# A change to a kernel

A Trainium2 kernel in raw Bass. Each change is traced through the code before it is run; then its result is given, and at the end why.

## The inputs

From the reference program:

~~~python
D_MODEL = 1024
BATCH = 1
SEQ = 512
DEPTH = 1
MIX_WIDTH = D_MODEL
N_MIXERS = 4
GROUP_WIDTH = MIX_WIDTH // N_MIXERS
HEADS_PER_GROUP = 4
HEAD_DIM = GROUP_WIDTH // HEADS_PER_GROUP
CONV_WIDTH = 31
MOBA_BLOCK = 256
MOBA_TOPK = 3
Q_CHUNK = 128
N_BUCKETS = 32
T5_MAX_DISTANCE = 128
POOL_WINDOWS = (2, 4, 8, 16)
N_POOL_GROUPS = len(POOL_WINDOWS)
POOL_GROUP_WIDTH = GROUP_WIDTH // N_POOL_GROUPS
SGU_CHUNK = 128
N_EXPERTS = 32
TOP_K = 4
D_FF = D_MODEL
SWIGLU_LIMIT = 7.0
SWIGLU_ALPHA = 1.702
EXPERT_BLOCK = 128
EPS = 1e-6
CONV_IN = 2 * GROUP_WIDTH
ATTN_IN = 3 * GROUP_WIDTH
POOL_IN = GROUP_WIDTH
SGU_IN = 2 * GROUP_WIDTH
CONV_OFF = 0
ATTN_OFF = CONV_OFF + CONV_IN
POOL_OFF = ATTN_OFF + ATTN_IN
SGU_OFF = POOL_OFF + POOL_IN
IN_WIDTH = SGU_OFF + SGU_IN
kernel_name = "hybrid_conv_moba_pool_sgu_moe"
_drawn_inputs = setup_inputs
def setup_inputs(seed: int = 0) -> dict:
    key = jax.random.key(seed)
    ks = jax.random.split(key, 28)
    f32 = jnp.float32
    def nrm(k, shape, scale):
        return jax.random.normal(k, shape, f32) * scale
    L, D, GW, H = DEPTH, D_MODEL, GROUP_WIDTH, HEADS_PER_GROUP
    return {
        'x': nrm(ks[0], (BATCH, SEQ, D), 1.0),
        'c': nrm(ks[1], (BATCH, D), 1.0),
        'w_mod': nrm(ks[2], (L, D, 6 * D), 0.5 * D ** -0.5),
        'b_mod': nrm(ks[3], (L, 6 * D), 0.02),
        'norm1_g': 1.0 + nrm(ks[4], (L, D), 0.05),
        'w_in': nrm(ks[5], (L, D, IN_WIDTH), D ** -0.5),
        'conv_w': nrm(ks[6], (L, CONV_WIDTH, GW), CONV_WIDTH ** -0.5),
        'conv_b': nrm(ks[7], (L, GW), 0.02),
        'conv_norm_g': 1.0 + nrm(ks[8], (L, GW), 0.05),
        'conv_norm_b': nrm(ks[9], (L, GW), 0.02),
        'rel_bias': nrm(ks[10], (N_BUCKETS, H), 0.3),
        'pool_w': nrm(ks[11], (L, N_POOL_GROUPS, POOL_GROUP_WIDTH, POOL_GROUP_WIDTH), POOL_GROUP_WIDTH ** -0.5),
        'pool_scale': 1.0 + nrm(ks[12], (L, GW), 0.05),
        'sgu_norm_g': 1.0 + nrm(ks[13], (L, GW), 0.05),
        'sgu_norm_b': nrm(ks[14], (L, GW), 0.02),
        'sgu_w': nrm(ks[15], (L, H, SGU_CHUNK, SGU_CHUNK), SGU_CHUNK ** -0.5),
        'sgu_b': 1.0 + nrm(ks[16], (L, H, SGU_CHUNK), 0.05),
        'mix_out_g': 1.0 + nrm(ks[17], (L, MIX_WIDTH), 0.05),
        'w_out': nrm(ks[18], (L, MIX_WIDTH, D), MIX_WIDTH ** -0.5),
        'norm2_g': 1.0 + nrm(ks[19], (L, D), 0.05),
        'router_w': nrm(ks[20], (L, D, N_EXPERTS), D ** -0.5),
        'router_b': nrm(ks[21], (L, N_EXPERTS), 0.01),
        'exp_w1': nrm(ks[22], (L, N_EXPERTS, D, 2 * D_FF), D ** -0.5),
        'exp_b1': nrm(ks[23], (L, N_EXPERTS, 2 * D_FF), 0.02),
        'exp_w2': nrm(ks[24], (L, N_EXPERTS, D_FF, D), D_FF ** -0.5),
        'exp_b2': nrm(ks[25], (L, N_EXPERTS, D), 0.02),
        'final_norm_g': 1.0 + nrm(ks[26], (D,), 0.05),
    }
def setup_inputs(seed=0):
    import zlib
    import numpy as np
    out = dict(_drawn_inputs(seed))
    spreads = {}
    factors = {'norm1_g': 2.842,
     'conv_b': 5.931,
     'conv_norm_g': 12.008,
     'conv_norm_b': 27.186,
     'pool_scale': 15.239,
     'sgu_norm_g': 31.628,
     'sgu_norm_b': 64.0,
     'sgu_b': 23.323,
     'mix_out_g': 3.122,
     'router_b': 22.847,
     'exp_b1': 8.0,
     'exp_b2': 23.769,
     'norm2_g': 2.673}
    for name, (base, spread) in spreads.items():
        noise = np.random.default_rng([zlib.crc32(name.encode()), seed]).standard_normal(out[name].shape)
        drawn = base * np.exp(spread * noise) if base else spread * noise
        out[name] = jnp.asarray(drawn.astype(out[name].dtype))
    for name, factor in factors.items():
        out[name] = (out[name] * factor).astype(out[name].dtype)
    return out
~~~

## The kernel

This version passes the check below. Parts that the changes do not touch are left out, as marked.

~~~python
import math
from contextlib import ExitStack
import numpy as np
import concourse.bass as bass
from concourse import mybir
ALU = mybir.AluOpType
# ... lines 7 to 12 stand in the diff
D, S = 1024, 512
NT = S // P
KC = D // P
GW, NH, HD = 256, 4, 64
TAPS = 31
PADT = TAPS - 1
NE, TOPK, DFF = 32, 4, 1024
LIM, ALPHA, EPS = 7.0, 1.702, 1e-6
MAXBLK = NE + S * TOPK // P
# ... lines 22 to 67 left out
def build(nc, a, consts_d, buckets_d, out_d):
    with ExitStack() as ctx:
        def sb(name, shape, dt=F32):
# ... lines 71 to 81 stand in the diff
        sguw_r = colsT[:, 5, :].rearrange("p (h j) -> p h j", h=NH)
        pc = sb("pc", [P, R_N + 2 * TAPS])
        taps = pc[:, R_N:R_N + 2 * TAPS]
        cond = sb("cond", [P, KC])
        mod = sb("mod", [P, 48])
        gs1 = sb("gs1", [P, KC])
        gs2 = sb("gs2", [P, KC])
        st = sb("st", [P, 160])
# ... lines 90 to 94 left out
        def view(kb, n):
            return arena[:, kb * 256:kb * 256 + n]
# ... lines 97 to 106 left out
        poolw = view(55, 2 * P).rearrange("p (c d) -> p c d", c=2)
        gate2 = view(56, D)
        bias_row = view(40, NDIST)[0:NH, :]
# ... lines 110 to 134 stand in the diff
        i8 = routing[:, 672:704].bitcast(U32).rearrange("p (t k) -> p t k", t=NT)
        i8f = routing[:, 704:736].rearrange("p (t k) -> p t k", t=NT)
        gk = routing[:, 736:752].rearrange("p (t k) -> p t k", t=NT)
        gsum = routing[:, 752:756]
        cnt = routing[:, 768:800]
# ... lines 140 to 150 stand in the diff
        cur_out = sb("cur_out", [P, 1], U32)
        cur_tok = sb("cur_tok", [P, 1], U32)
        cmp_be = view(0, MAXBLK * NE).rearrange("p (b e) -> p b e", b=MAXBLK)
        ps = ctx.enter_context(nc.psum_tensor("ps", [P, 8, 512], F32))
# ... lines 155 to 160 stand in the diff
        eps = cst[:, C_EPS:C_EPS + 1]
        def col(r):
            return pc[:, r:r + 1]
        l_cst, l_par, l_x, l_row, l_sgu = (sem("l_" + n) for n in ("cst", "par", "x", "row", "sgu"))
        l_w1 = [sem(f"l_w1_{k}") for k in range(KC)]
        l_w2 = [sem(f"l_w2_{c}") for c in range(4)]
        l_bt, l_x1, l_be, l_pw = (sem("l_" + n) for n in ("bt", "x1", "be", "pw"))
        l_fin = [sem(f"l_fin_{t}") for t in range(NT)]
        st_bias, st_h2, st_out = (sem("st_" + n) for n in ("bias", "h2", "out"))
        names = """e_act e_glu m_modA t_par c_par c_cond v_ss a_ss v_var a_sd v_xn t_bias c_bias v_mod0 m_mod0 c_mod t_hT a_hT
# ... lines 171 to 184 stand in the diff
        wout_r = a["w_out"].rearrange("l (c j p) n -> (l c) p j n", p=P, j=2)
        w1_r = a["exp_w1"].rearrange("l e (k p) n -> (l e) k p n", p=P)
        w2_r = a["exp_w2"].rearrange("l e (c p j) n -> (l e) c p (j n)", p=P, j=2)
        ys_r = ys_d.rearrange("(t p k) d -> t p (k d)", p=P, k=TOPK)
        out_r = out_d.rearrange("b (t p) d -> (b t) p d", p=P)
        N_PAR = 12
        def part(t):
            return slice(P * t, P * (t + 1))
# ... lines 193 to 199 left out
        def settle(eng):
            eng.wait_ge(s["v_tables"], 1)
        block = ctx.enter_context(nc.Block())
        @block.sync
        def _(sp):
# ... lines 205 to 222 left out
            for i in range(2 * KC):
# ... lines 224 to 228 left out
                else:
                    sp.dma_start(dst[:, 0, :], wmod_r[i - KC][:, 2, :]).then_inc(l_w2[i % 4], 16)
                    sp.dma_start(dst[:, 1, :], wmod_r[i - KC][:, 5, :]).then_inc(l_w2[i % 4], 16)
            for c in range(4):
                sp.wait_ge(s["g_added"], 2 * KC - 3 + c)
                sp.dma_start(w2_slots[:, c, :].rearrange("p (j n) -> p j n", j=2), wout_r[c]).then_inc(l_w2[c], 16)
            for k in range(KC):
                sp.wait_ge(s["p_proj"], NPROJ)
                sp.dma_start(w1_slots[:, k, :], w1_r[0, k]).then_inc(l_w1[k], 16)
# ... lines 238 to 257 stand in the diff
                    sp.dma_start(w2_slots[:, c, :], w2_r[e, c]).then_inc(l_w2[c], 16)
            ge0 = sp.value_load(bendi[0:1, 0:1], min_val=0, max_val=MAXBLK - 1)
            load_w1(1, ge0)
            with sp.Fori(2, NE) as e:
                ge_w1 = sp.value_load(bendi[0:1, bass.ds(e - 1, 1)], min_val=0, max_val=MAXBLK - 1)
                load_w1(e, ge_w1)
                ge_w2 = sp.value_load(bendi[0:1, bass.ds(e - 2, 1)], min_val=0, max_val=MAXBLK - 1)
                load_w2(e - 1, ge_w2)
# ... lines 266 to 280 stand in the diff
            for i, name in enumerate(("conv_norm_g", "conv_norm_b", "pool_scale", "sgu_norm_g", "sgu_norm_b")):
                pool.dma_start(lrows[:, i, :], a[name].to_broadcast([P, GW])).then_inc(l_row, 16)
            pool.dma_start(rb_sb[:], a["router_b"].to_broadcast([P, NE])).then_inc(l_row, 16)
# ... lines 284 to 299 left out
            for i in range(2 * KC):
# ... lines 301 to 303 left out
                if i % KC == 0:
                    nc.gpsimd.tensor_copy(acc12, w2_slots[:, i % 4, :]).then_inc(s["g_added"], 1)
                else:
                    pool.wait_ge(s["g_added"], i)
                    nc.gpsimd.tensor_tensor(acc12, acc12, w2_slots[:, i % 4, :], ALU.add).then_inc(s["g_added"], 1)
            pool.wait_ge(s["v_attO"], NA)
            pool.wait_ge(s["v_sguE"], 8)
# ... lines 311 to 316 stand in the diff
            pool.wait_ge(l_be, 96)
            nc.gpsimd.tensor_copy(b_bf, b_f32[0:96, :]).then_inc(s["g_bf"], 1)
            pool.wait_ge(s["g_bf"], 1)
            nc.gpsimd.tensor_tensor(b_f32[0:96, :], b_f32[0:96, :], b_bf, ALU.subtract).then_inc(s["g_bf"], 1)
            pool.wait_ge(s["g_bf"], 2)
            nc.gpsimd.tensor_copy(b_bf[32:64, :], b_f32[32:64, :]).then_inc(s["g_bf"], 1)
            nc.gpsimd.tensor_copy(b_bf[64:96, :], b_f32[64:96, :]).then_inc(s["g_bf"], 1)
            pool.wait_ge(s["g_bf"], 4)
            nc.gpsimd.tensor_tensor(b_f32[64:96, :], b_f32[64:96, :], b_bf[64:96, :], ALU.subtract).then_inc(s["g_bf"], 1)
            pool.wait_ge(s["g_bf"], 5)
            nc.gpsimd.tensor_copy(b_bf[64:96, :], b_f32[64:96, :]).then_inc(s["g_bf"], 1)
            def gather(g):
                pool.wait_ge(b_idx, g + 1)
                nc.gpsimd.tensor_copy(cur_tok[:], idx_tok[:, bass.ds(g, 1)]).then_inc(b_cur, 1)
                pool.wait_ge(b_cur, g + 1)
                pool.sem_inc(b_issued, 1)
                pool.indirect_dma_start(xg, None, h2_d, bass.IndirectOffsetOnAxis(ap=cur_tok[:], axis=0)).then_inc(b_gat, 16)
            def scatter(g):
                pool.wait_ge(b_yev, g + 2)
                nc.gpsimd.tensor_copy(cur_out[:], idx_out[:, bass.ds(g, 1)]).then_inc(b_curs, 1)
                pool.wait_ge(b_curs, g + 1)
                pool.sem_inc(b_issued, 1)
# ... lines 339 to 357 stand in the diff
            act.wait_ge(l_cst, 16)
            act.wait_ge(s["c_par"], 1)
            nc.scalar.activation(cond[:], pc[:, R_C:R_C + KC], ACT.Silu).then_inc(s["c_cond"], 1)
            act.wait_ge(l_x, 16)
            for t in range(NT):
                nc.scalar.activation(rows[:, t, :], x_sb[:, t, :], ACT.Square, accum_out=st[:, t:t + 1]).then_inc(s["a_ss"], 1)
            sq = [0]
# ... lines 365 to 373 left out
            for k in range(KC):
                act.wait_ge(s["t_hT"], k + 1)
                nc.scalar.activation(colsT[:, k, :], ps[:, k % 2, :], ACT.Identity, bias=mod[:, k:k + 1],
                                     scale=gs1[:, k:k + 1]).then_inc(s["a_hT"], 1)
            for i, (kind, n, _) in enumerate(PROJ):
# ... lines 379 to 390 left out
                if i >= 2:
                    c = i - 2
                    act.wait_ge(l_w2[c % 4], 16 * (c // 4 + 1) if c < KC else 32 * (c // 4))
                    nc.scalar.activation(w2_slots[:, c % 4, :], w2_slots[:, c % 4, :], ACT.Copy,
                                         scale=cond[:, c % KC:c % KC + 1]).then_inc(s["a_scaled"], 1)
# ... lines 396 to 399 left out
            def att_exp(i):
# ... lines 401 to 403 left out
                nc.scalar.activation(prob[:, i % 2, 0:n], prob[:, i % 2, 0:n], ACT.Exp, bias=st[:, 64 + i:65 + i],
                                     accum_out=st[:, 80 + i:81 + i]).then_inc(s["a_att"], 1)
# ... lines 406 to 420 left out
            for t in range(NT):
                for m in range(4):
                    nc.scalar.activation(sq_dump, rows[:, t, GW * m:GW * m + GW], ACT.Square,
                                         accum_out=st[:, 96 + 4 * t + m:97 + 4 * t + m]).then_inc(s["a_ss"], 1)
                    act.wait_ge(s["a_ss"], NT + 4 * t + m + 1)
            own_root(st[:, 112:128], st[:, 96:112], GW, NT + 16)
            for k in range(KC):
                act.wait_ge(s["t_mixT"], k + 1)
                nc.scalar.activation(colsT[:, k, :], ps[:, k % 2, :], ACT.Copy, scale=col(R_MIX + k)).then_inc(s["a_mixT"], 1)
            for t in range(NT):
                act.wait_ge(s["v_x1"], t + 1)
                nc.scalar.activation(rows[:, t, :], x1[:, t, :], ACT.Square, accum_out=st[:, 128 + t:129 + t]).then_inc(s["a_ss"], 1)
# ... lines 433 to 483 stand in the diff
        def _(dve):
            V = nc.vector
            chain = [0]
            def link(ins):
                chain[0] += 1
                ins.then_inc(s["v_chain"], 1)
                dve.wait_ge(s["v_chain"], chain[0])
# ... lines 491 to 535 left out
                V.tensor_copy(dst[q, 0:lag], src[q, 0:lag]).then_inc(s["v_chain"], 1)
# ... lines 537 to 625 left out
            for t in range(NT):
                r = rows[:, t, :].rearrange("p (m c) -> p m c", m=4)
                V.tensor_tensor(r, r, st[:, 112 + 4 * t:116 + 4 * t, None].to_broadcast([P, 4, GW]), ALU.mult).then_inc(s["v_mixed"], 1)
            for t in range(NT):
# ... lines 630 to 633 left out
                link(V.tensor_tensor(gated, po, gate1, ALU.mult))
                V.tensor_tensor(x1[:, t, :], x1[:, t, :], gated, ALU.add).then_inc(s["v_x1"], 1)
# ... lines 636 to 643 stand in the diff
            for t in range(NT):
                link(V.max(v8[:, t, :], lg[:, t, :]))
                link(V.max_index(i8[:, t, :], v8[:, t, :], lg[:, t, :]))
            link(V.tensor_copy(i8f, i8))
            V.tensor_tensor(gk, v8[:, :, 0:TOPK], v8[:, :, 0:1].to_broadcast([P, NT, TOPK]), ALU.subtract).then_inc(s["v_gexp"], 1)
# ... lines 649 to 674 left out
            for b in range(1, S // P):
                link(V.scalar_tensor_tensor(nblk, cnt, float(P * b), nblk, ALU.is_gt, ALU.add))
# ... lines 677 to 682 stand in the diff
                                 bstart[:, None, :].to_broadcast([P, NT, NE]), ALU.add))
            link(V.tensor_tensor(pos, pos, memb, ALU.mult))
            dve.wait_ge(s["g_bf"], 6)
# ... lines 686 to 692 left out
            last_b = dve.value_load(bendi[0:1, NE:NE + 1], min_val=0, max_val=MAXBLK - 2)
            def one_hot(g):
                e = dve.value_load(egi[0:1, bass.ds(g, 1)], min_val=0, max_val=NE - 1)
                dve.wait_ge(b_tab, g)
                for t in range(NT):
                    last = V.tensor_scalar(hot[:, t, :], slot_no, pos[:, t, bass.ds(e, 1)], None, ALU.is_equal)
                last.then_inc(b_hot, 1)
                dve.wait_ge(b_hot, g + 1)
                V.tensor_scalar(slot_no, slot_no, float(P), None, ALU.add).then_inc(b_chain, 1)
                dve.wait_ge(b_chain, g + 1)
            def table(g):
                dve.wait_ge(b_tab, g + 1)
                V.tensor_scalar(idx_out[:, bass.ds(g, 1)], ps[:, 6, 0:1], float(EMPTY), None, ALU.add)
                V.tensor_copy(idx_tok[:, bass.ds(g, 1)], ps[:, 6, 1:2])
                V.tensor_copy(gcol[:, bass.ds(g, 1)], ps[:, 6, 2:3]).then_inc(b_idx, 1)
# ... lines 708 to 761 stand in the diff
            def turn(bank, k, src, ev, done):
                for t in range(NT):
# ... lines 764 to 767 left out
            T.transpose(ps[:, 0, 0:R_N], parms[0:R_N, :], ident[0:R_N, 0:R_N]).then_inc(s["t_par"], 1)
            T.transpose(ps[:, 0, R_N:R_N + 2 * TAPS], taps_r, ident[0:2 * TAPS, 0:2 * TAPS]).then_inc(s["t_par"], 1)
# ... lines 770 to 880 left out
            last.then_inc(s["m_mod"], 1)
            pe.wait_ge(s["v_mixed"], NT)
            for k in range(KC):
                if k >= 2:
# ... lines 885 to 890 stand in the diff
                pe.wait_ge(l_w2[c], 112)
            for t in range(NT):
# ... lines 893 to 915 left out
            for t in range(NT):
                for j in range(t + 1):
                    T.matmul(ps[:, 3, NE * t:NE * t + NE], strict if j == t else ones, memb[:, j, :],
                             start=(j == 0), stop=(j == t))
# ... lines 920 to 999 stand in the diff
        "exp_w1", "exp_b1", "exp_w2", "exp_b2", "final_norm_g"]
# ... lines 1001 to 1017 left out
~~~

## The check

Each version is built for the chip and then run in the instruction-level simulator with its race detector on. The run must end, and the outputs must be finite and agree with the reference within bounds. A version can fail by a data race, a semaphore race, a deadlock, NaN or inf, wrong values, a read of memory that it has not written, or a refusal by the build. The simulator fills memory that was never written with NaN and refuses most reads of bytes that still belong to an earlier tile.

## Change 1, to the kernel above

~~~diff
--- before.py
+++ after.py
@@ -7,6 +7,7 @@
 ACT = mybir.ActivationFunctionType
 AX = mybir.AxisListType
 F32 = mybir.dt.float32
+F32R = mybir.dt.float32r
 BF16 = mybir.dt.bfloat16
 U32 = mybir.dt.uint32
 P = 128
@@ -71,11 +72,13 @@
             return ctx.enter_context(nc.sbuf_tensor(name, shape, dt))
         def sem(name):
             return ctx.enter_context(nc.semaphore(name))
-        w1_slots = sb("w1_slots", [P, KC, 2 * DFF])
-        w2_slots = sb("w2_slots", [P, 4, 2048])
+        hl_at = (nc.sbuf_base + 31) // 32 * 32
         rows = sb("rows", [P, NT, D])
         colsT = sb("colsT", [P, KC, S])
         arena = sb("arena", [P, 16384])
+        arena_at = hl_at + 32 * 1024
+        w1_slots = sb("w1_slots", [P, KC, 2 * DFF])
+        w2_slots = sb("w2_slots", [P, 4, 2048])
         cst = sb("cst", [P, C_N])
         parms, taps_r, sgub_r = colsT[:, 0, 0:P], colsT[0:2 * TAPS, 1, 0:P], colsT[0:NH, 2, 0:P]
         buckets = colsT[0:NBUCK + 1, 3:5, :].rearrange("p a s -> p (a s)")[:, 0:NDIST]
@@ -110,25 +113,32 @@
         dense = pT[:, 2:4, :].rearrange("p c s -> p (c s)")
         sqv = pT[:, 0:2, :].rearrange("p c s -> p (c s)")
         b_f32 = view(0, 3072)
-        b_bf = view(12, 1536).bitcast(BF16)[0:96, :]
+        gate2 = view(12, D)
         x1 = view(18, NT * D).rearrange("p (t c) -> p t c", t=NT)
-        gated = view(38, D)
-        sq_dump = view(42, GW)
-        g2row = view(46, D)
+        g2row = view(34, D)
+        gated = view(46, D)
         gate1 = view(50, D)
-        a_g, a_s, a_l = (view(4 * i, DFF) for i in range(3))
-        aT = view(34, D).rearrange("p (c s) -> p c s", c=KC)
-        xT = view(38, D).rearrange("p (c s) -> p c s", c=KC)
-        xg = view(42, D)
-        y_sb = view(46, D)
-        hot = view(50, NT * P).rearrange("p (t s) -> p t s", t=NT)
-        selA = view(52, P // 2).bitcast(BF16)
-        selB = arena[:, 52 * 256 + P // 2:52 * 256 + P].bitcast(BF16)
-        routing = view(60, 1024)
-        fin_g = rows[:, 0, :]
+        sq_dump = view(54, GW)
+        b_bf = view(57, 1536).bitcast(BF16)[0:96, :]
+        HI, LO = 0, 1
+        NRING = 3
+        w_ring = nc.alloc_sbuf_tensor_at("w_ring", [P, NRING, 2, 2048], F32R, offset=hl_at)
+        a_g, a_s, a_l = (view(16 + 4 * i, DFF) for i in range(3))
+        aT = nc.alloc_sbuf_tensor_at("aT", [P, 2, KC, P], F32R, offset=arena_at + 28 * 1024)
+        xT = nc.alloc_sbuf_tensor_at("xT", [P, 2, KC, P], F32R, offset=arena_at + 36 * 1024)
+        xg = view(44, D)
+        y_sb = view(48, D)
+        hot = view(52, NT * P).rearrange("p (t s) -> p t s", t=NT)
+        selA = view(54, P // 2).bitcast(BF16)
+        selB = arena[:, 54 * 256 + P // 2:54 * 256 + P].bitcast(BF16)
+        fin_x1 = w2_slots[:, :, 0:D]
+        fin_gate2 = w2_slots[:, 0, D:2 * D]
+        fin_g = w2_slots[:, 1, D:2 * D]
+        fin_sq = w2_slots[:, 2, D:2 * D]
+        routing = view(50, 1024)
         lg = routing[:, 0:NT * NE].rearrange("p (t e) -> p t e", t=NT)
         memb = routing[:, 128:256].rearrange("p (t e) -> p t e", t=NT)
-        pos = routing[:, 256:384].rearrange("p (t e) -> p t e", t=NT)
+        pos = view(63, 128).rearrange("p (t e) -> p t e", t=NT)
         eqk = routing[:, 384:512].rearrange("p (t e) -> p t e", t=NT)
         tmpk = routing[:, 512:640].rearrange("p (t e) -> p t e", t=NT)
         v8 = routing[:, 640:672].rearrange("p (t k) -> p t k", t=NT)
@@ -140,11 +150,11 @@
         nblk = routing[:, 800:832]
         bend = routing[:, 832:864]
         bstart = routing[:, 864:896]
-        slot_no = routing[:, 896:1024]
-        vtab = view(53, NT * NE * 4).rearrange("p (t e c) -> p t e c", t=NT, c=4)
+        slot_no = arena[:, 63 * 256 + 128:64 * 256]
+        vtab = view(55, NT * NE * 4).rearrange("p (t e c) -> p t e c", t=NT, c=4)
         egf = sb("egf", [P, MAXBLK])
         egi = sb("egi", [P, MAXBLK], U32)
-        bendi = sb("bendi", [P, NE + 1], U32)
+        bendi = sb("bendi", [P, NE + 2], U32)
         idx_out = sb("idx_out", [P, MAXBLK], U32)
         idx_tok = sb("idx_tok", [P, MAXBLK], U32)
         gcol = sb("gcol", [P, MAXBLK])
@@ -155,6 +165,8 @@
         bias_d = nc.dram_tensor("bias_scratch", [NH, NDIST], F32).ap()
         skew_d = nc.dram_tensor("skew_scratch", [NH, P, NDIST], F32).ap()
         h2_d = nc.dram_tensor("h2_scratch", [S, D], F32).ap()
+        x1_d = nc.dram_tensor("x1_scratch", [S, D], F32).ap()
+        g2_d = nc.dram_tensor("gate2_scratch", [1, D], F32).ap()
         ys_d = nc.dram_tensor("ys_scratch", [S * TOPK, D], F32).ap()
         ident = cst[:, C_ID:C_ID + P]
         ones = cst[:, C_ONES:C_ONES + P]
@@ -171,14 +183,16 @@
                    p_proj e_proj w1_free a_scaled g_added g_acc m_mod c_mod12 t_wmix c_wmix g_pw v_conv t_conv
                    v_convE v_poolT m_pool v_sgu m_sgu v_sguE s_att v_att a_att t_att a_attT o_att v_attO
                    v_cx a_silu v_mixed t_mixT a_mixT m_out v_x1 v_h2 t_h2T a_h2T m_lg v_gexp a_gexp v_memb m_rank
-                   v_tables g_bf v_chain v_conv_in""".split()
+                   v_tables g_bf v_chain t_rows2 credit""".split()
         s = {n: sem(n) for n in names}
-        (b_hot, b_tab, b_idx, b_gat, b_xps, b_xT, b_min, b_sig, b_hread, b_act, b_aps, b_aT, b_yev, b_sca,
+        h_w1, h_w2, d_w1, d_w2, p_w1, p_w2 = (sem(n) for n in ("h_w1", "h_w2", "d_w1", "d_w2", "p_w1", "p_w2"))
+        q_w1, q_w2 = sem("q_w1"), sem("q_w2")
+        st_x1, st_g2 = sem("st_x1"), sem("st_g2")
+        (b_hot, b_tab, b_idx, b_gat, b_xps, b_xH, b_xL, b_min, b_sig, b_hread, b_act, b_aps, b_aH, b_aL, b_yev, b_sca,
          b_selA, b_selB, b_chain, b_cur, b_curs, b_lin, b_issued) = (sem("b_" + n) for n in (
-             "hot", "tab", "idx", "gat", "xps", "xT", "min", "sig", "hread", "act", "aps", "aT", "yev",
+             "hot", "tab", "idx", "gat", "xps", "xH", "xL", "min", "sig", "hread", "act", "aps", "aH", "aL", "yev",
              "sca", "selA", "selB", "chain", "cur", "curs", "lin", "issued"))
-        w1_used, w2_used = sem("w1_used"), sem("w2_used")
-        f_sum, f_sq, f_sd, f_o = sem("f_sum"), sem("f_sq"), sem("f_sd"), sem("f_o")
+        f_ld, f_sum, f_sq, f_sd, f_o = (sem("f_" + n) for n in ("ld", "sum", "sq", "sd", "o"))
         x_rows = a["x"].rearrange("b (t p) d -> p (b t) d", p=P)
         wmod_r = a["w_mod"].rearrange("l (k p) (g n) -> (l k) p g n", p=P, g=6)
         win_r = a["w_in"].rearrange("l (k p) n -> (l k) p n", p=P)
@@ -238,20 +252,27 @@
             for t in range(NT):
                 sp.wait_ge(s["v_h2"], t + 1)
                 sp.dma_start(h2_d[part(t), :], rows[:, t, :]).then_inc(st_h2, 16)
+            for t in range(NT):
+                sp.dma_start(x1_d[part(t), :], x1[:, t, :]).then_inc(st_x1, 16)
+            sp.dma_start(g2_d, gate2[0:1, :]).then_inc(st_g2, 16)
             for c in range(4):
                 sp.wait_ge(s["m_out"], 2 * NT)
                 sp.dma_start(w2_slots[:, c, :], w2_r[0, c]).then_inc(l_w2[c], 16)
             sp.wait_ge(s["v_tables"], 1)
             def load_w1(e, ge):
                 for k in range(KC):
-                    sp.wait_ge(w1_used, ge * KC + (k + 1))
+                    sp.wait_ge(d_w1, ge * KC + (k + 1))
+                    settle(sp)
+                    sp.wait_ge(p_w1, ge * KC + (k + 1))
                     settle(sp)
                     sp.wait_ge(l_w1[k], 16 * (e + 2))
                     settle(sp)
                     sp.dma_start(w1_slots[:, k, :], w1_r[e, k]).then_inc(l_w1[k], 16)
             def load_w2(e, ge):
                 for c in range(4):
-                    sp.wait_ge(w2_used, ge * 4 + (c + 1))
+                    sp.wait_ge(d_w2, ge * 4 + (c + 1))
+                    settle(sp)
+                    sp.wait_ge(p_w2, ge * 4 + (c + 1))
                     settle(sp)
                     sp.wait_ge(l_w2[c], 16 * (e + 7))
                     settle(sp)
@@ -266,15 +287,25 @@
             ge_l = sp.value_load(bendi[0:1, NE - 2:NE - 1], min_val=0, max_val=MAXBLK - 1)
             load_w2(NE - 1, ge_l)
             last = sp.value_load(bendi[0:1, NE:NE + 1], min_val=0, max_val=MAXBLK - 2)
+            sp.wait_ge(d_w2, last * 4 + 8)
+            sp.wait_ge(p_w2, last * 4 + 8)
+            for c in range(4):
+                sp.wait_ge(l_w2[c], 16 * (NE + 7))
+            sp.wait_ge(st_x1, 16 * NT)
+            sp.wait_ge(st_g2, 16)
+            sp.dma_start(fin_x1, x1_d.rearrange("(t p) d -> p t d", p=P)).then_inc(f_ld, 16)
+            sp.dma_start(fin_gate2, g2_d.to_broadcast([P, D])).then_inc(f_ld, 16)
+            sp.dma_start(fin_g, a["final_norm_g"].rearrange("(l d) -> l d", l=1).to_broadcast([P, D])).then_inc(f_ld, 16)
             sp.wait_ge(b_sca, last * 16 + 16)
-            sp.wait_ge(w1_used, last * KC + 2 * KC)
+            sp.wait_ge(d_w1, last * KC + 2 * KC)
+            sp.wait_ge(p_w1, last * KC + 2 * KC)
             for k in range(KC):
                 sp.wait_ge(l_w1[k], 16 * (NE + 2))
             for t in range(NT):
                 sp.dma_start(w1_slots[:, 2 * t:2 * t + 2, :], ys_r[t].rearrange("p (a b) -> p a b", a=2)).then_inc(l_fin[t], 16)
             for t in range(NT):
                 sp.wait_ge(f_o, t + 1)
-                sp.dma_start(out_r[t], x1[:, t, :]).then_inc(st_out, 16)
+                sp.dma_start(out_r[t], fin_x1[:, t, :]).then_inc(st_out, 16)
             sp.wait_ge(st_out, 16 * NT)
         @block.gpsimd
         def _(pool):
@@ -311,6 +342,7 @@
             pool.dma_start(x1, x_rows).then_inc(l_x1, 16)
             pool.dma_start(gate1, a["b_mod"][:, 2 * D:3 * D].to_broadcast([P, D])).then_inc(l_x1, 16)
             pool.dma_start(g2row, a["b_mod"][:, 5 * D:6 * D].to_broadcast([P, D])).then_inc(l_x1, 16)
+            pool.wait_ge(s["m_mod"], 1)
             for j in range(3):
                 pool.dma_start(b_f32[32 * j:32 * j + 32, 0:2048], a["exp_b1"][0]).then_inc(l_be, 16)
                 pool.dma_start(b_f32[32 * j:32 * j + 32, 2048:3072], a["exp_b2"][0]).then_inc(l_be, 16)
@@ -339,19 +371,44 @@
                 pool.indirect_dma_start(ys_d, bass.IndirectOffsetOnAxis(ap=cur_out[:], axis=0), y_sb, None,
                                         bounds_check=S * TOPK - 1, oob_is_err=False).then_inc(b_sca, 16)
             pool.wait_ge(st_h2, 16 * NT)
-            pool.wait_ge(s["t_h2T"], KC)
-            pool.dma_start(fin_g, a["final_norm_g"].rearrange("(l d) -> l d", l=1).to_broadcast([P, D])).then_inc(l_x1, 16)
             pool.wait_ge(s["v_tables"], 1)
             last_b = pool.value_load(bendi[0:1, NE:NE + 1], min_val=0, max_val=MAXBLK - 2)
+            prev_b = pool.value_load(bendi[0:1, NE + 1:NE + 2], min_val=0, max_val=MAXBLK - 3)
+            Q = slice(1536, 2048)
+            def low_w1(g, k, off=0):
+                pool.wait_ge(h_w1, g * KC + (k + 1))
+                r = (k + off) % NRING
+                nc.gpsimd.tensor_tensor(w_ring[:, r, LO, Q], w1_slots[:, k, Q], w_ring[:, r, HI, Q].bitcast(F32),
+                                        ALU.subtract).then_inc(p_w1, 1)
+            def low_w2(g, c):
+                pool.wait_ge(h_w2, g * 4 + (c + 1))
+                r = (KC + c) % NRING
+                nc.gpsimd.tensor_tensor(w_ring[:, r, LO, Q], w2_slots[:, c, Q], w_ring[:, r, HI, Q].bitcast(F32),
+                                        ALU.subtract).then_inc(p_w2, 1)
+            def step(g, sca=True, w2=True, off=0):
+                for k in range(KC):
+                    low_w1(g, k, off)
+                    if k == 3 and sca:
+                        scatter(g - 2)
+                    if k == 5:
+                        gather(g + 1)
+                if w2:
+                    for c in range(4):
+                        low_w2(g - 1, c)
+                if sca:
+                    pool.wait_ge(b_sca, g * 16 - 16)
+                pool.wait_ge(b_gat, g * 16 + 32)
             gather(0)
+            pool.wait_ge(b_gat, 16)
             pool.wait_ge(b_xps, 1)
-            gather(1)
-            with pool.Fori(1, last_b + 1) as g:
-                pool.wait_ge(b_xps, g + 1)
-                pool.wait_ge(b_gat, g * 16 + 16)
-                gather(g + 1)
-                scatter(g - 1)
-                pool.wait_ge(b_sca, g * 16)
+            step(0, sca=False, w2=False, off=1)
+            step(1, sca=False)
+            with pool.Fori(2, last_b + 1) as g:
+                step(g)
+            scatter(prev_b)
+            for c in range(4):
+                low_w2(last_b, c)
+            pool.wait_ge(b_sca, last_b * 16)
             scatter(last_b)
         @block.scalar
         def _(act):
@@ -433,51 +490,86 @@
             own_root(st[:, 132:136], st[:, 128:132], D, 2 * NT + 16)
             for k in range(KC):
                 act.wait_ge(s["t_h2T"], k + 1)
-                nc.scalar.activation(colsT[:, k, :], ps[:, k % 2, :], ACT.Identity, bias=mod[:, 24 + k:25 + k],
-                                     scale=gs2[:, k:k + 1]).then_inc(s["a_h2T"], 1)
+                nc.scalar.activation(colsT[:, k, :], ps[:, k % 2, :], ACT.Copy).then_inc(s["a_h2T"], 1)
             act.wait_ge(s["v_gexp"], 1)
             nc.scalar.activation(gk[:], gk[:], ACT.Exp).then_inc(s["a_gexp"], 1)
             act.wait_ge(s["v_tables"], 1)
             last_b = act.value_load(bendi[0:1, NE:NE + 1], min_val=0, max_val=MAXBLK - 2)
-            def evac_xT(g):
+            prev_b = act.value_load(bendi[0:1, NE + 1:NE + 2], min_val=0, max_val=MAXBLK - 3)
+            def high_x(g):
                 act.wait_ge(b_xps, g + 1)
-                for k in range(KC):
-                    last = nc.scalar.activation(xT[:, k, :], ps[:, 6 + k // 4, P * (k % 4):P * (k % 4) + P], ACT.Identity,
-                                                bias=mod[:, 24 + k:25 + k], scale=gs2[:, k:k + 1])
-                last.then_inc(b_xT, 1)
-            def evac_aT(g):
-                act.wait_ge(b_aps, g + 1)
                 for j in range(2):
-                    last = nc.scalar.activation(aT[:, 4 * j:4 * j + 4, :], ps[:, 6 + j, :].rearrange("p (c q) -> p c q", c=4), ACT.Copy)
-                last.then_inc(b_aT, 1)
+                    last = nc.scalar.activation(xT[:, HI, 4 * j:4 * j + 4, :],
+                                                ps[:, 6 + j, :].rearrange("p (c q) -> p c q", c=4), ACT.Copy)
+                last.then_inc(b_xH, 1)
+            def high_a(n):
+                act.wait_ge(b_aps, n)
+                for j in range(2):
+                    last = nc.scalar.activation(aT[:, HI, 4 * j:4 * j + 4, :],
+                                                ps[:, 6 + j, :].rearrange("p (c q) -> p c q", c=4), ACT.Copy)
+                last.then_inc(b_aH, 1)
             def sigmoid(g):
                 for j in range(2):
                     act.wait_ge(b_min, g * 2 + (j + 1))
                     sl = slice(512 * j, 512 * j + 512)
                     nc.scalar.activation(a_s[:, sl], a_g[:, sl], ACT.Sigmoid, scale=ALPHA).then_inc(b_sig, 1)
-            def evac_y(g, wait_scatter):
-                act.wait_ge(w2_used, g * 4 + 8)
+            def evac_y(n, idx, wait_scatter=True):
+                act.wait_ge(q_w2, n * 4)
                 if wait_scatter:
-                    act.wait_ge(b_sca, g * 16)
+                    act.wait_ge(b_sca, idx * 16)
                 nc.scalar.activation(y_sb.rearrange("p (j n) -> p j n", j=2), ps[:, 4:6, :], ACT.Copy,
-                                     scale=gcol[:, bass.ds(g, 1)]).then_inc(b_yev, 1)
-            evac_xT(0)
-            sigmoid(0)
-            evac_xT(1)
-            evac_aT(0)
-            sigmoid(1)
-            evac_xT(2)
-            evac_y(0, False)
+                                     scale=gcol[:, bass.ds(idx, 1)]).then_inc(b_yev, 1)
+            def high_w1(g, k, e, off=0):
+                act.wait_ge(l_w1[k], e * 16 + 48)
+                nc.scalar.activation(w_ring[:, (k + off) % NRING, HI, :], w1_slots[:, k, :], ACT.Copy).then_inc(h_w1, 1)
+            def high_w2(g, c, e):
+                act.wait_ge(l_w2[c], e * 16 + 128)
+                nc.scalar.activation(w_ring[:, (KC + c) % NRING, HI, :], w2_slots[:, c, :], ACT.Copy).then_inc(h_w2, 1)
+            def expert(g):
+                return act.value_load(egi[0:1, bass.ds(g, 1)], min_val=0, max_val=NE - 1)
+            def step(g, last_y=True, tail=True, off=0):
+                e = expert(g)
+                if tail:
+                    e_before = expert(g - 1)
+                for k in range(KC):
+                    if k >= 3:
+                        act.wait_ge(q_w1, g * KC + (k - 2))
+                    elif last_y:
+                        act.wait_ge(q_w2, g * 4 + (k - 6))
+                    elif tail:
+                        act.wait_ge(q_w1, 6 + k)
+                    high_w1(g, k, e, off)
+                    if k == 2 and last_y:
+                        evac_y(g - 1, g - 2, wait_scatter=not (isinstance(g, int) and g <= 2))
+                    if k == 7 and tail:
+                        high_a(g)
+                if tail:
+                    for c in range(4):
+                        if c < 3:
+                            act.wait_ge(q_w1, g * KC + (6 + c))
+                        else:
+                            act.wait_ge(q_w2, g * 4 - 3)
+                        high_w2(g - 1, c, e_before)
+                high_x(g + 1)
+                sigmoid(g)
+            high_x(0)
+            step(0, last_y=False, tail=False, off=1)
+            step(1, last_y=False)
             with act.Fori(2, last_b + 1) as g:
-                evac_aT(g - 1)
-                sigmoid(g)
-                evac_xT(g + 1)
-                evac_y(g - 1, True)
-            evac_aT(last_b)
-            evac_y(last_b, True)
+                step(g)
+            evac_y(last_b, prev_b)
+            high_a(last_b + 1)
+            e_last = expert(last_b)
+            for c in range(4):
+                if c == 3:
+                    act.wait_ge(q_w2, last_b * 4 + 1)
+                else:
+                    act.wait_ge(q_w1, last_b * KC + (6 + c))
+                high_w2(last_b, c, e_last)
+            evac_y(last_b + 1, last_b)
             for t in range(NT):
                 act.wait_ge(f_sum, t + 1)
-                nc.scalar.activation(a_g, x1[:, t, :], ACT.Square, accum_out=st[:, t:t + 1]).then_inc(f_sq, 1)
+                nc.scalar.activation(fin_sq, fin_x1[:, t, :], ACT.Square, accum_out=st[:, t:t + 1]).then_inc(f_sq, 1)
                 act.wait_ge(f_sq, t + 1)
                 nc.scalar.activation(st[:, 4 + t:5 + t], st[:, t:t + 1], ACT.Sqrt, bias=eps, scale=1.0 / D).then_inc(f_sd, 1)
         @block.vector
@@ -636,8 +728,12 @@
                 dve.wait_ge(s["v_x1"], t + 1)
             dve.wait_ge(s["a_sd"], 5)
             link(V.reciprocal(st[:, 132:136], st[:, 132:136]))
-            for t in range(NT):
-                V.tensor_scalar(rows[:, t, :], x1[:, t, :], st[:, 132 + t:133 + t], None, ALU.mult).then_inc(s["v_h2"], 1)
+            dve.wait_ge(s["t_rows2"], 1)
+            for t in range(NT):
+                h2 = rows[:, t, :].rearrange("p (b n) -> p b n", b=2)
+                link(V.scalar_tensor_tensor(h2, x1[:, t, :].rearrange("p (b n) -> p b n", b=2), st[:, 132 + t:133 + t],
+                                            ps[:, 6:8, :], ALU.mult, ALU.mult))
+                V.tensor_tensor(h2, h2, ps[:, 0:2, :], ALU.add).then_inc(s["v_h2"], 1)
             dve.wait_ge(s["m_lg"], 1)
             link(V.tensor_tensor(lg, ps[:, 2, 0:NT * NE].rearrange("p (t e) -> p t e", t=NT),
                                  rb_sb[:, None, :].to_broadcast([P, NT, NE]), ALU.add))
@@ -677,6 +773,7 @@
             link(V.tensor_tensor_scan(bend, cst[:, C_ONES:C_ONES + NE], nblk, 0.0, ALU.mult, ALU.add))
             link(V.tensor_copy(bendi[:, 0:NE], bend))
             link(V.tensor_scalar(bendi[:, NE:NE + 1], bend[:, NE - 1:NE], 1.0, None, ALU.subtract))
+            link(V.tensor_scalar(bendi[:, NE + 1:NE + 2], bend[:, NE - 1:NE], 2.0, None, ALU.subtract))
             link(V.tensor_tensor(bstart, bend, nblk, ALU.subtract))
             link(V.tensor_scalar(bstart, bstart, float(P), 1.0, ALU.mult, ALU.add))
             link(V.tensor_tensor(pos, ps[:, 3, 0:NT * NE].rearrange("p (t e) -> p t e", t=NT),
@@ -708,54 +805,90 @@
             def select(dst, g, signal):
                 V.tensor_tensor(dst[0:96, :], cst[0:96, C_PM:C_PM + 1].to_broadcast([96, P]),
                                 egf[0:96, bass.ds(g, 1)].to_broadcast([96, P]), ALU.is_equal).then_inc(signal, 1)
-            def swiglu(g, first=False):
-                dve.wait_ge(w1_used, g * KC + 2 * KC)
+            def low_w1(g, k, off=0):
+                dve.wait_ge(h_w1, g * KC + (k + 1))
+                r = (k + off) % NRING
+                V.tensor_tensor(w_ring[:, r, LO, 0:1536], w1_slots[:, k, 0:1536], w_ring[:, r, HI, 0:1536].bitcast(F32),
+                                ALU.subtract).then_inc(d_w1, 1)
+            def low_w2(g, c):
+                dve.wait_ge(h_w2, g * 4 + (c + 1))
+                r = (KC + c) % NRING
+                V.tensor_tensor(w_ring[:, r, LO, 0:1536], w2_slots[:, c, 0:1536], w_ring[:, r, HI, 0:1536].bitcast(F32),
+                                ALU.subtract).then_inc(d_w2, 1)
+            def low_x(g):
+                dve.wait_ge(b_xH, g + 1)
+                V.tensor_tensor(xT[:, LO, :, :].rearrange("p c q -> p (c q)"), ps[:, 6:8, :].rearrange("p b n -> p (b n)"),
+                                xT[:, HI, :, :].bitcast(F32).rearrange("p c q -> p (c q)"), ALU.subtract).then_inc(b_xL, 1)
+            def low_a(n):
+                dve.wait_ge(b_aH, n)
+                V.tensor_tensor(aT[:, LO, :, :].rearrange("p c q -> p (c q)"), ps[:, 6:8, :].rearrange("p b n -> p (b n)"),
+                                aT[:, HI, :, :].bitcast(F32).rearrange("p c q -> p (c q)"), ALU.subtract).then_inc(b_aL, 1)
+            def clamp_glu(g):
+                dve.wait_ge(q_w1, g * KC + KC)
+                for j in range(2):
+                    V.tensor_scalar(a_g[:, 512 * j:512 * j + 512], ps[:, j, :], LIM, None, ALU.min).then_inc(b_min, 1)
+            def clamp_lin(g, first=False):
                 if not first:
                     dve.wait_ge(b_aps, g)
-                for j in range(2):
-                    sl = slice(512 * j, 512 * j + 512)
-                    V.tensor_scalar(a_g[:, sl], ps[:, j, :], LIM, None, ALU.min).then_inc(b_min, 1)
                 V.tensor_scalar(a_l.rearrange("p (b n) -> p b n", b=2), ps[:, 2:4, :], LIM, -LIM, ALU.min, ALU.max).then_inc(b_hread, 1)
-                dve.wait_ge(b_hread, g + 1)
-                dve.wait_ge(b_min, g * 2 + 2)
-                dve.wait_ge(b_sig, g * 2 + 1)
-                for j in range(2):
-                    sl = slice(512 * j, 512 * j + 512)
-                    V.scalar_tensor_tensor(a_l[:, sl], a_l[:, sl], 1.0, a_g[:, sl], ALU.add, ALU.mult).then_inc(b_lin, 1)
-                for j in range(2):
-                    sl = slice(512 * j, 512 * j + 512)
-                    dve.wait_ge(b_sig, g * 2 + (j + 1))
-                    dve.wait_ge(b_lin, g * 2 + (j + 1))
-                    V.tensor_tensor(a_l[:, sl], a_l[:, sl], a_s[:, sl], ALU.mult).then_inc(b_act, 1)
+            def swiglu(n):
+                dve.wait_ge(b_hread, n)
+                dve.wait_ge(b_min, n * 2)
+                V.scalar_tensor_tensor(a_l, a_l, 1.0, a_g, ALU.add, ALU.mult).then_inc(b_lin, 1)
+                dve.wait_ge(b_sig, n * 2)
+                dve.wait_ge(b_lin, n)
+                V.tensor_tensor(a_l, a_l, a_s, ALU.mult).then_inc(b_act, 1)
+            def step(g, tail=True, off=0):
+                for k in range(KC):
+                    low_w1(g, k, off)
+                    if k == 0:
+                        one_hot(g + 1)
+                    if k == 2 and tail:
+                        swiglu(g)
+                        if not (isinstance(g, int) and g < 2):
+                            dve.wait_ge(q_w2, g * 4 - 4)
+                        select(selB, g - 1, b_selB)
+                    if k == 4:
+                        table(g + 1)
+                    if k == 7 and tail:
+                        low_a(g)
+                if tail:
+                    for c in range(3):
+                        low_w2(g - 1, c)
+                clamp_glu(g)
+                if tail:
+                    low_w2(g - 1, 3)
+                clamp_lin(g, first=not tail)
+                low_x(g + 1)
+                select(selA, g + 1, b_selA)
             one_hot(0)
             table(0)
             select(selA, 0, b_selA)
-            one_hot(1)
-            table(1)
-            swiglu(0, first=True)
-            dve.wait_ge(w1_used, 2 * KC)
-            select(selA, 1, b_selA)
-            select(selB, 0, b_selB)
-            with dve.Fori(1, last_b + 1) as g:
-                one_hot(g + 1)
-                table(g + 1)
-                swiglu(g)
-                dve.wait_ge(w1_used, g * KC + 2 * KC)
-                select(selA, g + 1, b_selA)
-                dve.wait_ge(w2_used, g * 4 + 4)
-                select(selB, g, b_selB)
+            low_x(0)
+            dve.wait_ge(st_x1, 16 * NT)
+            step(0, tail=False, off=1)
+            step(1)
+            with dve.Fori(2, last_b + 1) as g:
+                step(g)
+            swiglu(last_b + 1)
+            dve.wait_ge(q_w2, last_b * 4)
+            select(selB, last_b, b_selB)
+            low_a(last_b + 1)
+            for c in range(4):
+                low_w2(last_b, c)
             for t in range(NT):
                 dve.wait_ge(l_fin[t], 16)
+                if t == 0:
+                    dve.wait_ge(f_ld, 48)
                 y4 = w1_slots[:, 2 * t:2 * t + 2, :].rearrange("p a (b n) -> p a b n", b=2)
                 link(V.tensor_tensor(y4[:, 0, :, :], y4[:, 0, :, :], y4[:, 1, :, :], ALU.add))
                 link(V.tensor_tensor(y4[:, 0, 0, :], y4[:, 0, 0, :], y4[:, 0, 1, :], ALU.add))
-                link(V.tensor_tensor(y4[:, 0, 0, :], y4[:, 0, 0, :], gate2, ALU.mult))
-                V.tensor_tensor(x1[:, t, :], x1[:, t, :], y4[:, 0, 0, :], ALU.add).then_inc(f_sum, 1)
-            dve.wait_ge(l_x1, 64)
+                link(V.tensor_tensor(y4[:, 0, 0, :], y4[:, 0, 0, :], fin_gate2, ALU.mult))
+                V.tensor_tensor(fin_x1[:, t, :], fin_x1[:, t, :], y4[:, 0, 0, :], ALU.add).then_inc(f_sum, 1)
             for t in range(NT):
                 dve.wait_ge(f_sd, t + 1)
                 link(V.reciprocal(st[:, 8 + t:9 + t], st[:, 4 + t:5 + t]))
-                V.scalar_tensor_tensor(x1[:, t, :], x1[:, t, :], st[:, 8 + t:9 + t], fin_g, ALU.mult, ALU.mult).then_inc(f_o, 1)
+                V.scalar_tensor_tensor(fin_x1[:, t, :], fin_x1[:, t, :], st[:, 8 + t:9 + t], fin_g, ALU.mult, ALU.mult).then_inc(f_o, 1)
         @block.tensor
         def _(pe):
             T = nc.tensor
@@ -885,6 +1018,10 @@
                     pe.wait_ge(s["a_mixT"], k - 1)
                 turn(k % 2, k, rows, None, s["t_mixT"])
             pe.wait_ge(s["a_mixT"], KC)
+            for k in range(KC):
+                for b, c in ((6, gs2[:, k:k + 1]), (0, mod[:, 24 + k:25 + k])):
+                    last = T.matmul(ps[:, b + k // 4, part(k % 4)], c.to_broadcast([P, P]), ident, start=True, stop=True)
+            last.then_inc(s["t_rows2"], 1)
             pe.wait_ge(s["c_mod12"], 3)
             pe.wait_ge(s["v_attO"], NA)
             for c in range(4):
@@ -920,80 +1057,97 @@
             for t in range(NT):
                 last = T.matmul(ps[:, 3, 128:128 + NE], ones, memb[:, t, :], start=(t == 0), stop=(t == NT - 1))
             last.then_inc(s["m_rank"], 1)
-            pe.nop().then_inc(w1_used, KC)
-            pe.nop().then_inc(w2_used, 4)
+            for used in (d_w1, p_w1):
+                pe.nop().then_inc(used, KC)
+            for used in (d_w2, p_w2):
+                pe.nop().then_inc(used, 4)
             pe.nop().then_inc(b_yev, 1)
             pe.wait_ge(s["v_tables"], 1)
             last_b = pe.value_load(bendi[0:1, NE:NE + 1], min_val=0, max_val=MAXBLK - 2)
             def expert(g):
                 return pe.value_load(egi[0:1, bass.ds(g, 1)], min_val=0, max_val=NE - 1)
-            def table(g):
+            def table(g, first=False):
                 e = expert(g)
                 pe.wait_ge(b_hot, g + 1)
-                pe.wait_ge(b_xT, g)
+                if not first:
+                    pe.wait_ge(b_xL, g)
                 for t in range(NT):
                     last = T.matmul(ps[:, 6, 0:4], hot[:, t, :], vtab[:, t, bass.ds(e, 1), :].rearrange("p e c -> p (e c)"),
                                     start=(t == 0), stop=(t == NT - 1))
                 last.then_inc(b_tab, 1)
-            def turn_rows(g, first=False):
+            def turn_rows(g):
                 pe.wait_ge(b_gat, g * 16 + 16)
                 pe.wait_ge(b_idx, g + 1)
-                if not first:
-                    pe.wait_ge(b_aT, g - 1)
                 for k in range(KC):
                     last = T.transpose(ps[:, 6 + k // 4, part(k % 4)], xg[:, P * k:P * k + P], ident)
                 last.then_inc(b_xps, 1)
-            def turn_act(g):
-                pe.wait_ge(b_act, g * 2 + 2)
+            def turn_act(n):
+                pe.wait_ge(b_act, n)
                 for i in range(KC):
                     last = T.transpose(ps[:, 6 + i // 4, part(i % 4)],
                                        a_l.rearrange("p (c q j) -> p c j q", c=4, j=2)[:, i // 2, i % 2, :], ident)
                 last.then_inc(b_aps, 1)
-            def up(g, e, first=False):
+            def up(g, tail=True, off=0):
                 pe.wait_ge(b_selA, g + 1)
-                pe.wait_ge(b_xT, g + 1)
-                if not first:
+                pe.wait_ge(b_xL, g + 1)
+                if tail:
                     pe.wait_ge(b_hread, g)
                 for n in range(4):
                     T.matmul(ps[:, n, :], selA[0:96, :], b_bf[:, 512 * n:512 * n + 512], start=True, stop=False)
                 for k in range(KC):
-                    pe.wait_ge(l_w1[k], e * 16 + 48)
+                    r = (k + off) % NRING
+                    pe.wait_ge(h_w1, g * KC + (k + 1))
+                    for x in (HI, LO):
+                        for n in range(4):
+                            T.matmul(ps[:, n, :], xT[:, x, k, :], w_ring[:, r, HI, 512 * n:512 * n + 512], start=False, stop=False)
+                    pe.wait_ge(d_w1, g * KC + (KC + k + 1))
                     for n in range(4):
-                        last = T.matmul(ps[:, n, :], xT[:, k, :], w1_slots[:, k, 512 * n:512 * n + 512],
+                        if n == 3:
+                            pe.wait_ge(p_w1, g * KC + (KC + k + 1))
+                        last = T.matmul(ps[:, n, :], xT[:, HI, k, :], w_ring[:, r, LO, 512 * n:512 * n + 512],
                                         start=False, stop=(k == KC - 1))
-                    last.then_inc(w1_used, 1)
-                    if k == 1:
+                    last.then_inc(q_w1, 1)
+                    if k == 0:
                         table(g + 1)
-                    if k == 4 and not first:
+                    if k == 4 and tail:
                         pe.wait_ge(b_idx, g + 2)
-                        turn_act(g - 1)
-            def down(g, e, first=False):
-                pe.wait_ge(b_selB, g + 1)
-                pe.wait_ge(b_aT, g + 1)
+                        turn_act(g)
+            def down(n, first=False):
+                pe.wait_ge(b_selB, n)
+                pe.wait_ge(b_aL, n)
                 if not first:
-                    pe.wait_ge(b_yev, g + 1)
-                for n in range(2):
-                    T.matmul(ps[:, 4 + n, :], selB[0:96, :], b_bf[:, 2048 + 512 * n:2560 + 512 * n], start=True, stop=False)
+                    pe.wait_ge(b_yev, n)
+                for j in range(2):
+                    T.matmul(ps[:, 4 + j, :], selB[0:96, :], b_bf[:, 2048 + 512 * j:2560 + 512 * j], start=True, stop=False)
                 for c in range(4):
-                    pe.wait_ge(l_w2[c], e * 16 + 128)
-                    for j in range(2):
-                        for n in range(2):
-                            last = T.matmul(ps[:, 4 + n, :], aT[:, 2 * c + j, :],
-                                            w2_slots[:, c, 1024 * j + 512 * n:1024 * j + 512 * n + 512],
-                                            start=False, stop=(c == 3 and j == 1))
-                    last.then_inc(w2_used, 1)
+                    r = (KC + c) % NRING
+                    pe.wait_ge(h_w2, n * 4 + (c - 3))
+                    for x, w in ((HI, HI), (LO, HI), (HI, LO)):
+                        if w == LO:
+                            pe.wait_ge(d_w2, n * 4 + (c + 1))
+                        for j in range(2):
+                            for h in range(2):
+                                if w == LO and j == 1 and h == 1:
+                                    pe.wait_ge(p_w2, n * 4 + (c + 1))
+                                at = 1024 * j + 512 * h
+                                last = T.matmul(ps[:, 4 + h, :], aT[:, x, 2 * c + j, :], w_ring[:, r, w, at:at + 512],
+                                                start=False, stop=(c == 3 and w == LO and j == 1))
+                    last.then_inc(q_w2, 1)
             pe.wait_ge(s["g_bf"], 6)
-            table(0)
-            turn_rows(0, first=True)
-            up(0, expert(0), first=True)
-            turn_rows(1, first=True)
-            with pe.Fori(1, last_b + 1) as g:
-                up(g, expert(g))
+            table(0, first=True)
+            turn_rows(0)
+            up(0, tail=False, off=1)
+            turn_rows(1)
+            up(1)
+            turn_rows(2)
+            down(1, first=True)
+            with pe.Fori(2, last_b + 1) as g:
+                up(g)
                 turn_rows(g + 1)
-                down(g - 1, expert(g - 1))
-            pe.wait_ge(b_xT, last_b + 2)
-            turn_act(last_b)
-            down(last_b, expert(last_b))
+                down(g)
+            pe.wait_ge(b_xL, last_b + 2)
+            turn_act(last_b + 1)
+            down(last_b + 1)
 _OUTS = [((1, S, D), "float32")]
 _INS = ["x", "c", "w_mod", "b_mod", "norm1_g", "w_in", "conv_w", "conv_b", "conv_norm_g", "conv_norm_b", "rel_bias", "pool_w",
         "pool_scale", "sgu_norm_g", "sgu_norm_b", "sgu_w", "sgu_b", "mix_out_g", "w_out", "norm2_g", "router_w", "router_b",
~~~

### Trace

1. Hunk by hunk.
- Layout: `rows`, `colsT` and `arena` (16, 16 and 64 KiB) now start at `hl_at`; the weight slots follow.
- `w_ring` (3 slots × HI/LO × 8 KiB = 48 KiB) overlays `rows`, `colsT` and arena KiB 0-16. `aT`, `xT`, `xg`, `y_sb`, `hot`, `b_bf`, `pos` and `gate2` move. `bendi` gains a column.
- DRAM scratch `x1_d`, `g2_d`; semaphores `h_*`, `d_*`, `p_*`, `q_*`, `b_xH/xL`, `b_aH/aL`, `st_x1`, `st_g2`.
- sync: stores x1 and gate2, waits on both halves of each low part, reloads them at the end.
- gpsimd: computes the low quarter columns 1536:2048; gather and scatter move inside `step`.
- scalar: computes HI parts and evacuates banks 6, 7 into `xT`/`aT` HI.
- vector: h2 now uses PSUM rows 6:8 and 0:2; low parts, swiglu and clamps rescheduled.
- - tensor: `t_rows2` matmuls; three-term up and down; the `b_aT` wait in `turn_rows` dropped.

2. Layout in bytes. Arena starts at `hl_at`+32 KiB. a_g, a_s, a_l take 16-28, aT 28-36, xT 36-44, xg 44-48, y_sb 48-52, hot 52-54, selA and selB 54-54.5, vtab 55-57, b_bf 57-63, pos 63-63.5, slot_no to 64. These are disjoint. `routing` at 50-54 shares with y_sb and hot, which are written only after the tables. Ring slot 2 spans arena 0-16, its LO half 8-16. Space grows by four bytes in `bendi`.

3. Ring rotation. Step 0 with off=1 uses slots 1,2,0,1,2,0,1,2; step 1 starts at slot 0 and runs to k=7 in slot 1; its four w2 chunks use 2,0,1,2; step 2 starts at 0 again. Reuse waits in `high_w1`: k=3 waits `q_w1` g*8+1, the chunk three back. In step 1, k=0 waits `q_w1, 6 + k` = 6, which is chunk 5 of step 0, in slot (5+1)%3=0. For w2, c=0 waits g*8+6, chunk k=5 in slot 2; c=3 waits `q_w2` g*4-3, i.e. c=0 of the same `down`. The rotation holds.

4. Can the mixture loop block? Trip 0: PE `table(0)`, `turn_rows(0)`, `up(0)`; `table(1)` after k=0 needs `b_hot` 2, from `one_hot(1)` after DVE's `low_w1(0,0)`, which needs `b_tab` 1, already given. `up(1)` needs `b_selA` 2 after `low_x(1)`, after `high_x(1)`, after `turn_rows(1)`, which needs `b_gat` 32 from the gather at k==5 of pool step 0. In step 1, `low_w2(0,3)` needs `high_w2(0,3)`, which needs `q_w2` 1 from `down(1)`; that needs `b_aL` 1, which DVE gives at k==7, earlier in its order. No cycle appears.

5. Mixed increments on `d_w1`: PE nops give 8, then DVE one per chunk. DVE's first follows `b_xps`, hence the nops, and PE waits `g*KC + (KC+k+1)`, consistently offset by 8. `low_w1` on DVE covers 0:1536 and Pool 1536:2048, and PE waits `p_w1` only before n==3 (1536:2048). That matches.

6. Is overwritten pre-loop data still being read? x1 at 18-34 is stored by DMA, and DVE waits `st_x1` 16*NT before `step(0)` writes a_g. gate2 at arena 12-16 equals slot 2 LO columns 1024:2048. It is read by `sp.dma_start(g2_d, gate2[0:1, :]).then_inc(st_g2, 16)`. DVE writes columns 1024:1536 there at `low_w1(0, 1, off=1)` and Pool writes the rest. The only wait on `st_g2` is on sync, after all blocks. `st_g2` is a new name, so no left-out line holds it. `st_x1` counts other DMAs, issued before this one, and the Trainium skill's DMA page states that a later DMA on one queue is not ordered with an earlier one's completion. So nothing orders this read with the write: an unordered pair, though a short DMA would normally be long done.

7. Banks 0, 1, 6, 7 for the h2 rows. `c.to_broadcast([P, P])` against `ident` yields the column as a row in every partition: correct. DVE reads `ps[:, 0:2, :]` for all four tiles, incrementing `v_h2` per tile. The h2 transposes also land in banks 0 and 1 (`ps[:, k % 2, :]`), through `turn`. Whether they wait for `v_h2` 4 or for each tile stands in left-out lines, so this stays open and carries no weight.

8. Banks 6 and 7 in the loop. Writers in PE order for trip g: `table(g+1)` into bank 6 at k==0, `turn_act(g)` into 6 and 7 at k==4, then after `up(g)` comes `turn_rows(g+1)` into 6 and 7. Readers: DVE `table(g+1)`, ACT `high_a(g)` and DVE `low_a(g)`, then `high_x(g+1)` and `low_x(g+1)`.

   `table(g+1)` against `low_x(g)`: PE waits `b_xL, g+1`. Closed. `turn_act(g)` against DVE `table(g+1)`: `pe.wait_ge(b_idx, g + 2)`. Closed.

   `turn_rows(g+1)` against `high_a(g)`/`low_a(g)`: the old body had `pe.wait_ge(b_aT, g - 1)`; the new body keeps only `b_gat` and `b_idx`. Does another wait cover it? Take g=1. `turn_rows(2)` waits `b_gat` 48 and `b_idx` 3. `b_idx` 3 is DVE's `table(2)` at k==4, before `low_a(1)` at k==7. The gather is issued by Pool at k==5, behind `low_w1(1, 5)`, and its own waits are only `b_idx` 3 and `b_cur`. Within `up(1)`, the last waits are `h_w1` 16, `d_w1` 24 and `p_w1` 24. ACT runs `high_w1(g, 7)` and only then `if k == 7 and tail: high_a(g)`. DVE runs `low_w1(g, 7)` and only then `low_a(g)`. Thus all three values can be met with both evacuations unfinished. `b_aL` is waited only in `down`, which follows `turn_rows`.

9. How near in time are they at g=1? DVE's increment for chunk 7 releases PE for four LO matmuls, then eight transposes into banks 6 and 7. The same completion releases DVE into `low_a(1)`, reading 1024 fp32 elements of banks 6 and 7 at one element per cycle, over a microsecond by the VectorE rates. PE's four 512-column matmuls take a similar or shorter time. Overlap is realistic, and without it the pair is still unordered. The PSUM page makes TensorE writing a bank and quadrant that VectorE reads a collision with wrong data, not a stall. The same happens on every trip 2..last_b.

10. Remaining places. xg: the gather for g+1 at k==5 follows `h_w1`, after `high_x(g)`, after `b_xps`; closed. y_sb: `evac_y` waits `b_sca`; closed. `fin_x1` load waits `d_w2`, `p_w2` and every `l_w2`; closed. Last trip: `turn_act(last_b + 1)` waits `b_xL, last_b + 2`; closed.

11. Weighing. The unordered PE write in `turn_rows(g+1)` against `low_a(g)` holds on every schedule from g=1, since the only guard was removed. The gate2 store against ring slot 2 LO is a second unordered pair, met earlier in program order. Both are data races of SBUF or PSUM. No blocking cycle and no refusal is seen, so the forecast is a data race reported first.

Verdict before the run: it fails with a data race (chance of passing: 10 in 100).

### Result

The version failed with a data race.

~~~text
RaceCondition: Single-core race (core 0)
WRITE(w_ring_49) without proper synchronization with prior op READ(arena) that updates st_g2 to 16, but this WRITE only waited on st_g2 >= 0. The prior op is SDMA packets on HWDGE queue of SP (qSPDynamicHW) engines 0 (#74 on engine 0).
Prior Instruction I-165 :  SP DMACopy out=[dt.float32@gate2_scratch_set:[[1024, 1], [1, 1024]]] in=[dt.float32@arena_set+3072:[[16384, 1], [1, 1024]]] queue=qSPDynamicHW mode=Copy oob_is_err=True cce_op=AluOpType.bypass single_packet=False ant_dge_precooked=True  update:S[st_g2]+=16
Current Instruction I-694 :  PL TensorTensor wait:S[h_w1]>=2 out=[dt.float32r@w_ring_49_set+11776:[[12288, 128], [1, 512]]] in=[dt.float32@w1_slots_set+3584:[[16384, 128], [1, 512]], dt.float32@w_ring_49_set+9728:[[12288, 128], [1, 512]]] op=AluOpType.subtract  update:S[p_w1]++1
~~~

## Trying a fix

Step 6 found it: I-165 is the gate2 store, I-694 Pool's `low_w1(0, 1, off=1)`; ring offset 11776 is slot 2 LO column 1536. Pool and DVE each need `st_g2` 16. Step 8's `turn_rows` against `low_a` is mended too.

~~~diff
--- before.py
+++ after.py
@@ -372,4 +372,5 @@
                                         bounds_check=S * TOPK - 1, oob_is_err=False).then_inc(b_sca, 16)
             pool.wait_ge(st_h2, 16 * NT)
+            pool.wait_ge(st_g2, 16)
             pool.wait_ge(s["v_tables"], 1)
             last_b = pool.value_load(bendi[0:1, NE:NE + 1], min_val=0, max_val=MAXBLK - 2)
@@ -867,4 +868,5 @@
             low_x(0)
             dve.wait_ge(st_x1, 16 * NT)
+            dve.wait_ge(st_g2, 16)
             step(0, tail=False, off=1)
             step(1)
@@ -1077,4 +1079,6 @@
                 last.then_inc(b_tab, 1)
             def turn_rows(g):
+                if not (isinstance(g, int) and g < 2):
+                    pe.wait_ge(b_aL, g - 1)
                 pe.wait_ge(b_gat, g * 16 + 16)
                 pe.wait_ge(b_idx, g + 1)
~~~

Both writers of slot 2 LO now follow the full count of the gate2 store, which sync issues without needing either of them. `turn_rows(g + 1)` waits for `b_aL` g, given by `low_a(g)`; that needs `turn_act(g)` inside `up(g)`, already issued, so no cycle arises. No space is added. The remaining risk is another unordered pair or a numerical fault later in the loop, which the early stop would have hidden. Chance of passing: 85 in 100.

The patched version passed the check.

The run confirms that the reported race is gone and that no other failure shows in the simulator; the patched version was not run on a chip. The `st_g2` waits cure the fault on both LO writers. The `b_aL` wait was not tested alone; by the code it closes step 8's pair, and it gives up only the overlap of `turn_rows(g + 1)` with `high_a(g)` and `low_a(g)`, which was unsafe.

## Why change 1 failed

The rule is the message's, and the Trainium skill's DMA page agrees: the full completion count is what shows that a DMA has finished. Before the change `gate2` was `view(56, D)`, with no ring over it and no such store.

On a chip nothing orders the pair either, so gate2 could be stored corrupted; the small store is issued long before, so harm is possible but improbable. Not run.

The trace in hindsight. The forecast was right. Step 6 decided it: it named the store, the ring slot laid over it, Pool's share of the write and the missing wait.

Steps 8 and 9 found a second fault, the reuse of banks 6 and 7 by `turn_rows(g+1)`. The message does not show it, and alone it was not run. The code supports it, and the patched version removes it: `pe.wait_ge(b_aL, g - 1)` asks `b_aL` 1 of `turn_rows(2)`, the count that `low_a(1)` posts. Step 9's timing is an estimate, and two of its details are too short: DVE's increment for chunk 7 releases only three of the four LO matmuls, since the one at `n == 3` also waits for `p_w1` 24, and `low_a(1)` also waits for `b_aH` 1. The pair is unordered all the same. Step 7 cannot be decided from the printed lines.

To carry over. When a new buffer is laid over memory that a DMA still reads, check that the first overwrite on every writing engine comes after a wait for that DMA's full count, made on that engine or on one whose later signal it waits for. When an evacuation is split in two, the old wait must cover both readers; a wait for the last one is enough where it follows the other, as `low_a` follows `high_a` through `b_aH`.
